# Sample-attention phase reworked: page-slot schedule, four turned-key buffers, per-bank softmax, early start of the output projection

A Trainium2 kernel in raw Bass, reviewed for correctness before it was run.

## The reference

~~~python
import functools
import jax, jax.numpy as jnp
from jax import lax
import numpy as np
D_MODEL = 2048
BATCH = 1
SEQ = 512
DEPTH = 1
DEC_BATCH = 8
DEC_SEQ = 4
PAST_LEN = 2048
PAGE_SIZE = 128
N_HEADS = 8
HEAD_DIM = 128
ATTN_WIDTH = N_HEADS * HEAD_DIM
N_KV_HEADS = 2
GROUP = N_HEADS // N_KV_HEADS
KV_WIDTH = N_KV_HEADS * HEAD_DIM
IDX_HEADS = 16
IDX_DIM = 64
TOPK_MAX = 256
QBLOCK = 128
ROPE_THETA = 10000.0
CONV_WIDTH = D_MODEL - ATTN_WIDTH
CONV_KERNEL = 31
D_FF = -(-8 * D_MODEL // (3 * 256)) * 256
EPS = 1e-6
SPLIT_SIZES = (ATTN_WIDTH, KV_WIDTH, KV_WIDTH, IDX_HEADS * IDX_DIM, IDX_DIM, IDX_HEADS, 2 * CONV_WIDTH)
IN_WIDTH = sum(SPLIT_SIZES)
kernel_name = 'dsa_conformer_hybrid_step'
def rms_norm(x, g):
    xf = x.astype(jnp.float32)
    y = xf * lax.rsqrt(jnp.mean(xf * xf, axis=-1, keepdims=True) + EPS)
    return (y * g.astype(jnp.float32)).astype(x.dtype)
def layer_norm(x, g, b):
    xf = x.astype(jnp.float32)
    mu = jnp.mean(xf, axis=-1, keepdims=True)
    xc = xf - mu
    y = xc * lax.rsqrt(jnp.mean(xc * xc, axis=-1, keepdims=True) + EPS)
    return (y * g.astype(jnp.float32) + b.astype(jnp.float32)).astype(x.dtype)
def rope(x, pos):
    half = x.shape[-1] // 2
    freqs = ROPE_THETA ** (-jnp.arange(half, dtype=jnp.float32) / half)
    ang = pos.astype(jnp.float32)[:, None] * freqs[None, :]
    cos = jnp.cos(ang)[:, None, :]
    sin = jnp.sin(ang)[:, None, :]
    xf = x.astype(jnp.float32)
    x1, x2 = xf[..., :half], xf[..., half:]
    return jnp.concatenate([x1 * cos - x2 * sin, x2 * cos + x1 * sin], axis=-1).astype(x.dtype)
def project(n, w_in, pos):
    B, T, _ = n.shape
    p = n @ w_in
    splits = np.cumsum(SPLIT_SIZES)[:-1].tolist()
    q, k, v, qi, ki, wi, u = jnp.split(p, splits, axis=-1)
    q = rope(q.reshape(B, T, N_HEADS, HEAD_DIM), pos)
    k = rope(k.reshape(B, T, N_KV_HEADS, HEAD_DIM), pos)
    v = v.reshape(B, T, N_KV_HEADS, HEAD_DIM)
    qi = rope(qi.reshape(B, T, IDX_HEADS, IDX_DIM), pos)
    ki = rope(ki.reshape(B, T, 1, IDX_DIM), pos)[:, :, 0]
    wi = wi * (IDX_HEADS ** -0.5)
    return q, k, v, qi, ki, wi, u
def indexer_scores(qi, wi, ki):
    dots = jnp.einsum('bqhd,bsd->bqhs', qi, ki, preferred_element_type=jnp.float32) * (IDX_DIM ** -0.5)
    return jnp.einsum('bqh,bqhs->bqs', wi.astype(jnp.float32), jax.nn.relu(dots))
def sparse_attend(q, k_sel, v_sel, valid):
    B, Q = q.shape[:2]
    qg = q.reshape(B, Q, N_KV_HEADS, GROUP, HEAD_DIM)
    s = jnp.einsum('bqkgd,bqskd->bqkgs', qg, k_sel, preferred_element_type=jnp.float32) * (HEAD_DIM ** -0.5)
    s = jnp.where(valid[:, :, None, None, :], s, -jnp.inf)
    p = jax.nn.softmax(s, axis=-1).astype(v_sel.dtype)
    o = jnp.einsum('bqkgs,bqskd->bqkgd', p, v_sel)
    return o.reshape(B, Q, ATTN_WIDTH)
_gather_rows = jax.vmap(lambda rows, idx: rows[idx])
def prompt_attention(q, k, v, qi, ki, wi):
    B, T = q.shape[:2]
    topk = min(TOPK_MAX, T // 4)
    key_pos = jnp.arange(T)
    def block(i):
        start = i * QBLOCK
        qb = lax.dynamic_slice_in_dim(q, start, QBLOCK, axis=1)
        qib = lax.dynamic_slice_in_dim(qi, start, QBLOCK, axis=1)
        wib = lax.dynamic_slice_in_dim(wi, start, QBLOCK, axis=1)
        qpos = start + jnp.arange(QBLOCK)
        sc = indexer_scores(qib, wib, ki)
        sc = jnp.where((key_pos[None, :] <= qpos[:, None])[None], sc, -jnp.inf)
        _, idx = lax.top_k(sc, topk)
        valid = idx <= qpos[None, :, None]
        return sparse_attend(qb, _gather_rows(k, idx), _gather_rows(v, idx), valid)
    out = lax.map(block, jnp.arange(T // QBLOCK))
    return out.transpose(1, 0, 2, 3).reshape(B, T, ATTN_WIDTH)
def sample_attention(q, k_new, v_new, qi, ki_new, wi, cache_k, cache_v, cache_idx_k, page_table):
    B, T = q.shape[:2]
    past = page_table.shape[1] * PAGE_SIZE
    L = past + T
    topk = min(TOPK_MAX, L // 4)
    ki_past = cache_idx_k[page_table].reshape(B, past, IDX_DIM)
    ki_all = jnp.concatenate([ki_past, ki_new.astype(ki_past.dtype)], axis=1)
    qpos = past + jnp.arange(T)
    sc = indexer_scores(qi, wi, ki_all)
    sc = jnp.where((jnp.arange(L)[None, :] <= qpos[:, None])[None], sc, -jnp.inf)
    _, idx = lax.top_k(sc, topk)
    valid = idx <= qpos[None, :, None]
    in_past = idx < past
    pidx = jnp.minimum(idx, past - 1)
    phys = page_table[jnp.arange(B)[:, None, None], pidx // PAGE_SIZE]
    slot = pidx % PAGE_SIZE
    nidx = jnp.clip(idx - past, 0, T - 1)
    k_sel = jnp.where(in_past[..., None, None], cache_k[phys, slot], _gather_rows(k_new, nidx))
    v_sel = jnp.where(in_past[..., None, None], cache_v[phys, slot], _gather_rows(v_new, nidx))
    return sparse_attend(q, k_sel, v_sel, valid)
def conformer_conv(u, conv_prev, conv_dw, conv_dw_bias, conv_ln_g, conv_ln_b):
    a, gate = jnp.split(u, 2, axis=-1)
    g = a * jax.nn.sigmoid(gate)
    buf = jnp.concatenate([conv_prev.astype(g.dtype), g], axis=1)
    y = lax.conv_general_dilated(buf, conv_dw[:, None, :].astype(buf.dtype), window_strides=(1,),
                                 padding='VALID', dimension_numbers=('NWC', 'WIO', 'NWC'),
                                 feature_group_count=CONV_WIDTH)
    y = jax.nn.silu(layer_norm(y + conv_dw_bias, conv_ln_g, conv_ln_b))
    return y, buf[:, -(CONV_KERNEL - 1):]
def hybrid_layer(x, pos, conv_prev, attend, norm_attn, w_in, conv_dw, conv_dw_bias, conv_ln_g, conv_ln_b,
                 w_out, norm_ffn, w_gate, w_up, w_down):
    n = rms_norm(x, norm_attn)
    q, k, v, qi, ki, wi, u = project(n, w_in, pos)
    a = attend(q, k, v, qi, ki, wi)
    c, conv_new = conformer_conv(u, conv_prev, conv_dw, conv_dw_bias, conv_ln_g, conv_ln_b)
    h = x + jnp.concatenate([a, c], axis=-1) @ w_out
    n2 = rms_norm(h, norm_ffn)
    h = h + (jax.nn.silu(n2 @ w_gate) * (n2 @ w_up)) @ w_down
    return h, k, v, ki, conv_new
def setup_inputs(seed: int = 0) -> dict:
    key = jax.random.key(seed)
    ks = jax.random.split(key, 20)
    f32 = jnp.float32
    n_pages = PAST_LEN // PAGE_SIZE
    n_pool = (DEC_BATCH * n_pages * 5) // 4
    def nrm(k, shape, s):
        return jax.random.normal(k, shape, f32) * s
    page_table = jax.random.permutation(ks[6], n_pool)[:DEC_BATCH * n_pages].reshape(DEC_BATCH, n_pages).astype(jnp.int32)
    return {
        'x_prompt': nrm(ks[0], (BATCH, SEQ, D_MODEL), 1.0),
        'x_sample': nrm(ks[1], (DEC_BATCH, DEC_SEQ, D_MODEL), 1.0),
        'cache_k': nrm(ks[2], (DEPTH, n_pool, PAGE_SIZE, N_KV_HEADS, HEAD_DIM), 1.0),
        'cache_v': nrm(ks[3], (DEPTH, n_pool, PAGE_SIZE, N_KV_HEADS, HEAD_DIM), 1.0),
        'cache_idx_k': nrm(ks[4], (DEPTH, n_pool, PAGE_SIZE, IDX_DIM), 1.0),
        'state_conv': nrm(ks[5], (DEPTH, DEC_BATCH, CONV_KERNEL - 1, CONV_WIDTH), 0.5),
        'page_table': page_table,
        'norm_attn': 1.0 + nrm(ks[7], (DEPTH, D_MODEL), 0.05),
        'w_in': nrm(ks[8], (DEPTH, D_MODEL, IN_WIDTH), D_MODEL ** -0.5),
        'conv_dw': nrm(ks[9], (DEPTH, CONV_KERNEL, CONV_WIDTH), CONV_KERNEL ** -0.5),
        'conv_dw_bias': nrm(ks[10], (DEPTH, CONV_WIDTH), 0.02),
        'conv_ln_g': 1.0 + nrm(ks[11], (DEPTH, CONV_WIDTH), 0.05),
        'conv_ln_b': nrm(ks[12], (DEPTH, CONV_WIDTH), 0.02),
        'w_out': nrm(ks[13], (DEPTH, D_MODEL, D_MODEL), D_MODEL ** -0.5),
        'norm_ffn': 1.0 + nrm(ks[14], (DEPTH, D_MODEL), 0.05),
        'w_gate': nrm(ks[15], (DEPTH, D_MODEL, D_FF), D_MODEL ** -0.5),
        'w_up': nrm(ks[16], (DEPTH, D_MODEL, D_FF), D_MODEL ** -0.5),
        'w_down': nrm(ks[17], (DEPTH, D_FF, D_MODEL), D_FF ** -0.5),
        'norm_final': 1.0 + nrm(ks[18], (D_MODEL,), 0.05),
    }
def reference(x_prompt, x_sample, cache_k, cache_v, cache_idx_k, state_conv, page_table,
              norm_attn, w_in, conv_dw, conv_dw_bias, conv_ln_g, conv_ln_b, w_out, norm_ffn,
              w_gate, w_up, w_down, norm_final):
    B, T = x_prompt.shape[:2]
    Bs, Ts = x_sample.shape[:2]
    past = page_table.shape[1] * PAGE_SIZE
    pos_p = jnp.arange(T, dtype=jnp.int32)
    pos_s = past + jnp.arange(Ts, dtype=jnp.int32)
    conv_zero = jnp.zeros((B, CONV_KERNEL - 1, CONV_WIDTH), x_prompt.dtype)
    hp, hs = x_prompt, x_sample
    kp, vp, ip, cp, kss, vss, iss, css = [], [], [], [], [], [], [], []
    for l in range(DEPTH):
        weights = (norm_attn[l], w_in[l], conv_dw[l], conv_dw_bias[l], conv_ln_g[l], conv_ln_b[l],
                   w_out[l], norm_ffn[l], w_gate[l], w_up[l], w_down[l])
        hp, k_, v_, i_, c_ = hybrid_layer(hp, pos_p, conv_zero, prompt_attention, *weights)
        kp.append(k_); vp.append(v_); ip.append(i_); cp.append(c_)
        attend_s = functools.partial(sample_attention, cache_k=cache_k[l], cache_v=cache_v[l],
                                     cache_idx_k=cache_idx_k[l], page_table=page_table)
        hs, k_, v_, i_, c_ = hybrid_layer(hs, pos_s, state_conv[l], attend_s, *weights)
        kss.append(k_); vss.append(v_); iss.append(i_); css.append(c_)
    y_prompt = rms_norm(hp, norm_final)
    y_sample = rms_norm(hs, norm_final)
    return (y_prompt, y_sample,
            jnp.stack(kp), jnp.stack(vp), jnp.stack(ip), jnp.stack(cp),
            jnp.stack(kss), jnp.stack(vss), jnp.stack(iss), jnp.stack(css))
_drawn_inputs = setup_inputs
def setup_inputs(seed=0):
    import zlib
    import numpy as np
    out = dict(_drawn_inputs(seed))
    spreads = {}
    factors = {'conv_dw_bias': 3.185, 'conv_ln_b': 6.484}
    for name, (base, spread) in spreads.items():
        noise = np.random.default_rng([zlib.crc32(name.encode()), seed]).standard_normal(out[name].shape)
        drawn = base * np.exp(spread * noise) if base else spread * noise
        out[name] = __import__('jax').numpy.asarray(drawn.astype(out[name].dtype))
    for name, factor in factors.items():
        out[name] = (out[name] * factor).astype(out[name].dtype)
    return out
~~~

## The kernel before

This version passed the check below.

Parts that the change does not touch are left out, as marked.

~~~python
from contextlib import ExitStack, contextmanager
import numpy as np
import concourse.bass as bass
from concourse import mybir
F32 = mybir.dt.float32
F32R = mybir.dt.float32r
BF16 = mybir.dt.bfloat16
I32 = mybir.dt.int32
ALU = mybir.AluOpType
ACT = mybir.ActivationFunctionType
AX = mybir.AxisListType
P = 128
D = 2048
SEQ = 512
B, T = 8, 4
NS = B * T
NT = SEQ + NS
HALF = NT // 2
KT = D // P
NH, NKV, HD = 8, 2, 128
GRP = NH // NKV
IH, ID = 16, 64
PAST, PAGE = 2048, 128
NPG = PAST // PAGE
CW_, CK = 1024, 31
CT = CW_ // P
DFF = 5632
EPS = 1e-6
KP_, KS_ = min(256, SEQ // 4), min(256, (PAST + T) // 4)
INVALID, TAKEN, MASKED = -3.0e38, -3.3e38, -1.0e30
ISCALE = float(ID) ** -0.5 * float(IH) ** -0.5
ASCALE = float(HD) ** -0.5
COL_Q, COL_K, COL_V, COL_QI, COL_KI = 0, 1024, 1280, 1536, 2560
COL_U = COL_KI + ID + IH
KIW = ID + IH
EARLY = 12
NA = 10
ND = CK - NA
CN = ND + 2
RING = 4
IB = 4
SLOTS, RSLOTS = 16, 12
SPP = 2
UK = 8
CH, CJ = 4, 11
DK = (6, 5)
P_QI = 0
P_U = P_QI + 4
P_Q = P_U + 8
P_K = P_Q + 4
P_V = P_K + 1
P_OUT = P_V + 1
P_FFN = P_OUT + KT // 2
P_CH = CJ + KT // 2
P_ALL = P_FFN + CH * P_CH
M_U, M_OUT, M_FFN, M_ALL = 2 * P_U + 1, 2 * P_OUT + 1, 2 * P_FFN + 1, 2 * P_ALL + 1
NCONST = 14
SEG = PAST // 4
SGW = SEG + NS
RB = 32
NB = SGW // RB
PAD = 16
NSK = PAST + NS
SW = [P * (i + 1) for i in range(4)]
SO = [0, 0, 256, 640]
BO = [0, 128, 384, 768]
# ... lines 67 to 72 left out
class Chain:
    def __init__(self, eng, sem):
        self.eng, self.sem, self.n, self.reg = eng, sem, 0, 0
    def link(self, ins):
        ins.then_inc(self.sem, 1)
        self.n += 1
        self.eng.wait_ge(self.sem, self.n + self.reg)
    @contextmanager
    def loop(self, start, end, per):
# ... lines 82 to 87 left out
def build(nc, a, o):
    with ExitStack() as ctx:
        def sem(name):
            return ctx.enter_context(nc.semaphore(name))
        base = -(-nc.sbuf_base // 32) * 32
        ctx.enter_context(nc.sbuf_tensor("fence", [P, 53194], F32))
# ... lines 94 to 162 left out
        tapS = at("tapS", [P, B, T, CK], F32, S0 + 17408)
        y2 = at("y2", [P, SEQ], F32, S0 + 21760)
        tap = at("tap", [P, 2, SEQ], F32, S0 + 49728)
        vT = at("vT", [P, NKV, NT], F32, S0 + 49728)
        kN = at("kN", [P, 5, 256], F32, S0 + 38848)
        mu = at("mu", [P, NT], F32, S0 + 21760)
        rl = at("rl", [P, NT], F32, S0 + 23936)
        sq = at("sq", [P, 2, NT], F32, S0 + 49728)
        pP = at("pP", [P, 3, SEQ], F32, S0 + 36672)
        pPT = at("pPT", [P, 2, 4, P], F32, S0 + 42816)
        ring_pages = at("ring_pages", [P, RSLOTS, 4, 256], F32, 0)
        own_pages = at("own_pages", [P, SLOTS - RSLOTS, 4, 256], F32, R0)
        kpT = at("kpT", [P, 2, NKV, 512], F32, R0 + 16384)
        pS = at("pS", [P, NSK], F32, S0 + 36672)
        pST = at("pST", [P, 17, P], F32, S0 + 44992)
        oS = at("oS", [P, 256], F32, S0 + 36672)
        h = at("h", [P, KT, NT], F32, S0)
        hidh = at("hidh", [P, CJ, NT], F32R, S0 + 34816)
        hidl = at("hidl", [P, CJ, NT], F32R, S0 + 58752)
        gt = at("gt", [P, NT], F32, S0 + 82688)
        ut = at("ut", [P, NT], F32, S0 + 84864)
        rstd2 = at("rstd2", [P, NT], F32, S0 + 87040)
        hg = at("hg", [P, KT, NT], F32, S0 + 34816)
        xTr = at("xTr", [P, 2, NT], F32, S0 + 69632)
        sq2 = at("sq2", [P, NT], F32, S0 + 73984)
# ... lines 188 to 193 left out
        ps = ctx.enter_context(nc.psum_tensor("ps", [P, 8, 512], F32))
# ... lines 195 to 254 left out
        NPOOL = ic.shape[0]
# ... lines 256 to 265 left out
        def row_banks(i):
            return flat[0:tok[i], D * (i % 2):D * (i % 2) + D]
        def pv_bank(kv):
            rows = ps[:, (4, 7)[kv], 0:P].rearrange("p (b v g t) -> p b v g t", b=4, v=NKV, g=GRP)
            return rows[:, :, kv, :, :].rearrange("p b g t -> p g b t")
        def mixed(x, kv, g):
            c0 = SEQ + 4 * T * g
            return x[:, GRP * kv:GRP * kv + GRP, c0:c0 + 4 * T].rearrange("p g (b t) -> p g b t", b=4)
        def rows_out(eng, dst, src, last, width, sem_done):
            eng.copy(dst[:, 0:4, :], src.rearrange("p (i d) -> p i d", i=4))
            eng.copy(dst[0:NS, 4, :], last).then_inc(sem_done, 1)
        def store_rows(eng, prompt, sample, src, sem_done):
            eng.dma_start(prompt.rearrange("(i p) d -> p i d", p=P), src[:, 0:4, :]).then_inc(sem_done, 16)
            eng.dma_start(sample, src[0:NS, 4, :]).then_inc(sem_done, 16)
        def index_pages(eng, b, g0, g1, landed):
            if b >= IB:
                eng.wait_ge(s_it, 2 * (b - IB + 1))
            with eng.Fori(g0, g1) as g:
                pg = eng.value_load(page[0:1, bass.ds(b * NPG + g, 1)], min_val=0, max_val=NPOOL - 1)
                eng.dma_start(idxN[:, b % IB, bass.ds(g, 1), :].rearrange("p a d -> p (a d)"),
                              ic[bass.ds(pg, 1), :, :].rearrange("a s d -> (a s) d")).then_inc(landed[b % IB], 16)
        def page_slot(n):
            s = n % SLOTS
            return ring_pages[:, s, :, :] if s < RSLOTS else own_pages[:, s - RSLOTS, :, :]
        def half_bank(q, kv):
            return 5 + (2 * q + kv) % 3
        def page_numbers(eng, g, k0, k1):
            at0 = [64 * g + NPG * (m % 4) + 4 * (m // 4) for m in range(16)]
            return [[eng.value_load(page[0:1, p + k:p + k + 1], min_val=0, max_val=NPOOL - 1) for k in range(k0, k1)]
                    for p in at0]
        def page_chunks(eng, k0, k1, landed):
            eng.wait_ge(s_page, 16)
            numbers = page_numbers(eng, 0, k0, k1)
            eng.wait_ge(s_mm, 2 * M_OUT)
            for n in range(64):
                g, v, s = n // 32, n // 16 % 2, n % SLOTS
                if n == 32:
                    numbers = page_numbers(eng, 1, k0, k1)
                if n == RSLOTS:
                    eng.wait_ge(s_mix, CT)
                if n >= SLOTS:
                    eng.wait_ge(s_chunk, 2 * (n - SLOTS + 1))
                for k in range(k0, k1):
                    eng.dma_start(page_slot(n)[:, k, :],
                                  (kc, vc)[v][bass.ds(numbers[n % 16][k - k0], 1), :, :].rearrange("a s d -> (a s) d")
                                  ).then_inc(landed[s], 16)
        @block.sync
        def _(sp):
            def load(u, src, k=UK, cols=P):
                if not u.first:
                    sp.wait_ge(s_lo, u.n - RING + 1)
                sp.dma_start(raw[:, u.slot, 0:k, 0:cols], src).then_inc(s_raw[u.slot], 16)
            def col(w, c, hf):
                return w[:, UK * hf:UK * hf + UK, bass.ds(c, P)]
            sp.dma_start(ident[:, :], a["c_ident"]).then_inc(s_vec, 16)
            sp.dma_start(vecA[:, :], a["norm_attn"][0].rearrange("(k p) -> k p", p=P)).then_inc(s_vec, 16)
            for i in range(5):
                sp.dma_start(xN[i][0:tok[i], :], x_rows[i]).then_inc(s_xn[i], 16)
# ... lines 324 to 338 left out
                index_pages(sp, b, NPG // 2, NPG, s_iks)
            with sp.Fori(1, 8) as i:
                conv_input(i)
            with sp.Fori(0, 4) as i:
                for q in range(4):
                    load(Unit(P_Q + i, q), col(w_in, COL_Q + 256 * i + P * (q // 2), q % 2))
            for q in range(8):
                load(Unit(P_K, q), col(w_in, COL_K + P * (q // 2), q % 2))
            page_chunks(sp, 0, SPP, s_pg)
            def residual(i, s):
                sp.dma_start(xTr[:, s, :], xT_dram[:, bass.ds(2 * i + s, 1), :].rearrange("p a n -> p (a n)")
                             ).then_inc(s_xr[s], 16)
            sp.wait_ge(s_chunk, 2 * (64 - SLOTS + RSLOTS))
            for q in range(4):
                load(Unit(P_OUT, q), col(w_out, P * (q // 2), q % 2))
            sp.wait_ge(s_sp[0], 32)
            sp.wait_ge(s_sp[1], 32)
            sp.wait_ge(s_gl, 4)
            for s in range(2):
                residual(0, s)
            with sp.Fori(1, 8) as i:
                for q in range(4):
                    load(Unit(P_OUT + i, q), col(w_out, 256 * i + P * (q // 2), q % 2))
                    if q % 2:
                        sp.wait_ge(s_ev, M_OUT + 2 * i + q // 2 - 1)
                        residual(i, q // 2)
            with sp.Fori(0, CH) as c:
# ... lines 366 to 388 left out
        def _(pool):
# ... lines 390 to 395 left out
            nc.gpsimd.memset(ones[:, :], 1.0).then_inc(s_pool, 1)
            nc.gpsimd.memset(qpad[:, :, :, :], 0.0).then_inc(s_pool, 1)
            nc.gpsimd.memset(stat[:, :], EPS).then_inc(s_pool, 1)
            pool.wait_ge(s_xn[4], 16)
            pool.dma_start(tab[:, :, :], a["c_rope"]).then_inc(s_const, 16)
# ... lines 401 to 483 left out
        def _(act):
# ... lines 485 to 525 left out
            nc.scalar.copy(vec[:, 16:56], ps[:, 4, 0:40]).then_inc(s_cc, 1)
            nc.scalar.copy(cw[:, :, :], ps[:, 5, 0:CT * CK].rearrange("p (c k) -> p c k", c=CT)).then_inc(s_cc, 1)
            for q in range(4, 6):
                hi(Unit(-1, 2 + q))
# ... lines 530 to 561 left out
            for c in range(CT):
                act.wait_ge(s_stt, c + 1)
                nc.scalar.copy(stT[:, c, :], ps[:, 4 + c % 4, 0:240]).then_inc(s_stc, 1)
            def sigmoid_gate(m):
                act.wait_ge(s_ev, m + 1)
                nc.scalar.activation(sg[:, :], sg[:, :], ACT.Sigmoid).then_inc(s_sg, 1)
            def state_rows(c):
                act.wait_ge(s_tt, c + 1)
                nc.scalar.copy(cout[:, bass.ds(c * P, P)], ps[0:CK - 1 + NS, 6, 0:P]).then_inc(s_co, 1)
            def tap_products(c, a0, a1):
                for k in range(a0, a1):
# ... lines 573 to 578 left out
                    nc.scalar.activation(dst, gbuf[:, ND + k:ND + k + SEQ], ACT.Copy,
                                         scale=cw[:, bass.ds(c, 1), ND + k]).then_inc(s_tap, 1)
            def conv_highs(i):
                act.wait_ge(s_tg, i)
# ... lines 583 to 609 left out
            for c in range(CT):
                act.wait_ge(s_yn, c + 1)
                nc.scalar.activation(y[:, c, :], y[:, c, :], ACT.Silu, bias=vec[:, 48 + c:49 + c],
                                     scale=vec[:, 40 + c:41 + c]).then_inc(s_ysl, 1)
            hi4(P_K)
            act.wait_ge(s_nt, 2)
# ... lines 616 to 618 left out
            for c in range(CT):
                nc.scalar.copy(xhi[:, 8 + c, :], y[:, c, :]).then_inc(s_yh, 1)
                if c == 1:
                    act.wait_ge(s_nt, 3)
                    rows_out(nc.scalar, vN, flat[:, 2048:3072], ps[0:NS, 6, 0:256], 256, s_nc)
            act.wait_ge(s_ko, 32)
            for x in range(32 + 3):
                if x < 32:
# ... lines 627 to 630 left out
                    nc.scalar.activation(pP[:, x % 3, 0:w], ps[:, (4, 5, 0, 1)[x % 4], 0:w], ACT.Exp,
                                         bias=stat[:, 24 + x % 4:25 + x % 4], scale=ASCALE,
                                         accum_out=stat[:, 28 + x % 4:29 + x % 4]).then_inc(s_p, 1)
                if 0 <= x - 2 < 32:
                    z = x - 2
                    act.wait_ge(s_pt, z + 1)
                    if z >= 2:
                        act.wait_ge(s_o, z - 1)
                    nb = z // 8 + 1
                    nc.scalar.copy(pPT[:, z % 2, 0:nb, :], ps[:, (6, 2)[z % 2], 0:P * nb].rearrange(
                        "p (k n) -> p k n", k=nb)).then_inc(s_pc, 1)
                if x >= 3 and (x - 3) % 4 == 3:
                    z = x - 3
                    act.wait_ge(s_o, z + 1)
                    h0, q0 = z % 8 - 3, P * (z // 8)
                    nc.scalar.copy(xhi[:, h0:h0 + 4, q0:q0 + P], ps[:, (7, 3)[z // 4 % 2], :].rearrange(
                        "p (k n) -> p k n", k=4)).then_inc(s_oh, 1)
            for g in range(2):
                for q in range(16 * g, 16 * g + 16):
                    act.wait_ge(s_chunk, 32 * g + 2 * q + 1)
                    if q >= 2:
                        act.wait_ge(s_ks, q // 2)
                    nc.scalar.copy(kpT[:, q % 2, 0, :], ps[:, half_bank(q, 0), :]).then_inc(s_kca, 1)
                act.wait_ge(s_gm, g + 1)
                if g == 0:
                    act.wait_ge(s_o, 32)
                else:
                    act.wait_ge(s_gt, 5)
                nc.scalar.activation(pS[:, :], score_row, ACT.Exp, bias=stat[:, 32:33], scale=ASCALE,
                                     accum_out=stat[:, 33:34]).then_inc(s_gp, 1)
                for c in range(5):
                    act.wait_ge(s_gt, 5 * g + c + 1)
                    if g == 1 and c == 0:
                        act.wait_ge(s_gl, 2)
                    if c < 4:
                        nc.scalar.copy(pST[:, 4 * c:4 * c + 4, :], ps[:, 5 + c % 2, :].rearrange(
                            "p (k n) -> p k n", k=4)).then_inc(s_gc, 1)
                    else:
                        nc.scalar.copy(pST[0:NS, 16, :], ps[0:NS, 5, 0:P]).then_inc(s_gc, 1)
                if g == 1:
                    hi4(P_V)
                act.wait_ge(s_chunk, 64 * g + 64)
                nc.scalar.copy(oS[:, :], ps[:, 7, 0:256]).then_inc(s_os, 1)
                act.wait_ge(s_ot, g + 1)
                for kv in range(NKV):
                    nc.scalar.copy(mixed(xhi, kv, g), pv_bank(kv)).then_inc(s_gh, 1)
            def square(j):
                act.wait_ge(s_h, j + 1)
                act.wait_ge(s_sqs, j + 1)
                nc.scalar.activation(halves(sq2[:, :]), tile_of(h, j), ACT.Square).then_inc(s_sqh, 1)
            with act.Fori(0, 8) as i:
                for s in range(2):
                    hi(Unit(P_OUT + i, 4 + 2 * s))
                    hi(Unit(P_OUT + i, 5 + 2 * s))
                    square(2 * i + s)
            act.wait_ge(s_mm, 2 * M_FFN)
            for k in range(KT):
                nc.scalar.copy(xhi[:, k, :], hg[:, k, :]).then_inc(s_n2h, 1)
            act.wait_ge(s_sums, 4)
            nc.scalar.activation(halves(rstd2[:, :]), ps[:, 4:6, 0:HALF], ACT.Sqrt, bias=stat[:, 0:1], scale=1.0 / D
                                 ).then_inc(s_sqrt, 1)
            def ffn_act(c, last):
                p0 = P_FFN + P_CH * c
                with act.Fori(0, CJ) as j:
                    hi(Unit(p0 + j, 4))
                    hi(Unit(p0 + j, 5))
                    act.wait_ge(s_ev, 2 * p0 + 2 * j + 2)
                    nc.scalar.activation(gt[:, :], gt[:, :], ACT.Silu).then_inc(s_silu, 1)
                    hi(Unit(p0 + j, 6))
                    hi(Unit(p0 + j, 7))
                    act.wait_ge(s_hm, CJ * c + j + 1)
                    nc.scalar.copy(tile_of(hidh, j), halves(ut[:, :])).then_inc(s_hh, 1)
                with act.Fori(0, 7 if last else 8) as i:
                    hi4(p0 + CJ + i)
# ... lines 705 to 707 left out
            for i in range(5):
# ... lines 709 to 711 left out
                nc.scalar.activation(junk2[0:tok[i], :], row_banks(i), ACT.Square,
                                     accum_out=stat[0:tok[i], 40 + i:41 + i]).then_inc(s_ys, 1)
                act.wait_ge(s_ys, 2 * i + 1)
                nc.scalar.activation(stat[0:tok[i], 48 + i:49 + i], stat[0:tok[i], 40 + i:41 + i], ACT.Sqrt,
                                     bias=stat[0:tok[i], 0:1], scale=1.0 / D).then_inc(s_ys, 1)
        @block.vector
        def _(dve):
            ve = nc.vector
            ch = Chain(dve, s_dve)
            def lo(u, cols=P):
                dve.wait_ge(s_hi, u.n + 1)
                ve.tensor_tensor(wlo[:, u.slot, :, 0:cols], raw[:, u.slot, :, 0:cols],
# ... lines 724 to 731 left out
            for n in range(20):
# ... lines 733 to 745 left out
                if n == 11:
                    dve.wait_ge(s_sqrt, 1)
                    ch.link(ve.reciprocal(stat[:, 16:21], stat[:, 16:21]))
                    for t in range(5):
                        ve.tensor_scalar(diag[0:tok[t], t, 0:tok[t]], ident[0:tok[t], 0:tok[t]],
                                         stat[0:tok[t], 16 + t:17 + t], None, ALU.mult).then_inc(s_rd, 1)
                if n == 10:
                    lo(Unit(-1, 4), KIW)
# ... lines 754 to 775 left out
            ve.tensor_tensor(rt2[32:64], acc(1, 0, 32), s2[32:64], ALU.mult)
            ve.tensor_tensor(halves(wT[:, :]), acc(1, 64, 80), rs2[0:16], ALU.mult).then_inc(s_ev, 1)
            dve.wait_ge(s_ev, 1)
            ch.link(ve.tensor_tensor(kiT[0:64, :], kiT[0:64, :], rt[0:64, :], ALU.add))
            ve.tensor_copy(kiT[64:128, :], kiT[0:64, :]).then_inc(s_proj, 1)
            def rope(dst, slot, m, before, cos, sin, width):
# ... lines 782 to 784 left out
                for p0 in range(0, P, r):
                    q0 = p0 + r if p0 // r % 2 == 0 else p0 - r
                    ins = ve.tensor_tensor(rt2[p0:p0 + r], acc(slot, q0, q0 + r), sin[p0:p0 + r], ALU.mult)
                ins.then_inc(s_ev, 1)
                dve.wait_ge(s_ev, m + 1)
                ve.tensor_tensor(dst, dst, rt2, ALU.add).then_inc(s_proj, 1)
            def pair(p, first, second, mid=None, lows=True):
                if lows:
                    lo(Unit(p, 4))
# ... lines 794 to 1000 left out
            dve.wait_ge(s_sums, 2)
            ve.tensor_scalar(halves(mu[:, :]), ps[:, 6:8, 0:HALF], 1.0 / CW_, None, ALU.mult).then_inc(s_mu, 1)
            topk_sample(R1, 2)
            R1 += 2
# ... lines 1005 to 1008 left out
            dve.wait_ge(s_sqrt, 2)
            ve.reciprocal(rl[:, :], rl[:, :]).then_inc(s_rl, 1)
            def join_lists():
                pair_lists()
# ... lines 1013 to 1029 left out
            for c in range(CT):
                dve.wait_ge(s_yh, c + 1)
                ve.tensor_tensor(xlo[:, 8 + c, :], y[:, c, :], xhi[:, 8 + c, :].bitcast(F32), ALU.subtract
                                 ).then_inc(s_mix, 1)
            for kv in range(NKV):
                last = ve.tensor_copy(
# ... lines 1036 to 1038 left out
            for x in range(32 + 4):
# ... lines 1040 to 1049 left out
                if 0 <= x - 1 < 32:
                    z = x - 1
                    dve.wait_ge(s_p, z + 1)
                    ch.link(ve.reciprocal(stat[:, 28 + z % 4:29 + z % 4], stat[:, 28 + z % 4:29 + z % 4]))
                    ve.tensor_scalar(pP[:, z % 3, 0:SW[z // 8]], pP[:, z % 3, 0:SW[z // 8]],
                                     stat[:, 28 + z % 4:29 + z % 4], None, ALU.mult).then_inc(s_pn, 1)
                if x >= 4 and (x - 4) % 4 == 3:
                    z = x - 4
                    dve.wait_ge(s_oh, z // 4 + 1)
                    h0, q0 = z % 8 - 3, P * (z // 8)
                    ve.tensor_tensor(xlo[:, h0:h0 + 4, q0:q0 + P],
                                     ps[:, (7, 3)[z // 4 % 2], :].rearrange("p (k n) -> p k n", k=4),
                                     xhi[:, h0:h0 + 4, q0:q0 + P].bitcast(F32), ALU.subtract).then_inc(s_ol, 1)
            for g in range(2):
                for q in range(16 * g, 16 * g + 16):
                    dve.wait_ge(s_chunk, 32 * g + 2 * q + 2)
                    if q >= 2:
                        dve.wait_ge(s_ks, q // 2)
                    ve.tensor_copy(kpT[:, q % 2, 1, :], ps[:, half_bank(q, 1), :]).then_inc(s_kcd, 1)
                dve.wait_ge(s_gb, g + 1)
                ch.link(ve.reduce_max(stat[:, 34:35], score_row, AX.X))
                ve.tensor_scalar(stat[:, 32:33], stat[:, 34:35], -ASCALE, None, ALU.mult).then_inc(s_gm, 1)
                dve.wait_ge(s_gp, g + 1)
                ch.link(ve.reciprocal(stat[:, 33:34], stat[:, 33:34]))
                ve.tensor_scalar(pS[:, :], pS[:, :], stat[:, 33:34], None, ALU.mult).then_inc(s_gn, 1)
                if g == 1:
                    dve.wait_ge(s_lo, 4 * P_V + 6)
                    for q in range(4):
                        lo(Unit(P_V, 4 + q))
                for kv in range(NKV):
                    dve.wait_ge(s_gh, 2 * g + kv + 1)
                    ve.tensor_tensor(mixed(xlo, kv, g), pv_bank(kv), mixed(xhi, kv, g).bitcast(F32),
                                     ALU.subtract).then_inc(s_gl, 1)
            ve.memset(sqa[:, :], 0.0).then_inc(s_sqs, 1)
            dve.wait_ge(s_sqs, 1)
            def residual(j, s, count):
                dve.wait_ge(s_xr[s], count)
                ve.tensor_tensor(tile_of(h, j), acc(s), halves(xTr[:, s, :]), ALU.add).then_inc(s_ev, 1)
                dve.wait_ge(s_ev, M_OUT + j + 1)
                ve.tensor_scalar(tile_of(hg, j), tile_of(h, j), vec[:, bass.ds(16 + j, 1)], None, ALU.mult
                                 ).then_inc(s_h, 1)
                dve.wait_ge(s_sqh, j + 1)
                ve.tensor_tensor(sqa[:, :], sqa[:, :], sq2[:, :], ALU.add).then_inc(s_sqs, 1)
                dve.wait_ge(s_sqs, j + 2)
            with dve.Fori(0, 8) as i:
                pair(P_OUT + i, lambda: residual(2 * i, 0, 16 * i + 16), lambda: residual(2 * i + 1, 1, 16 * i + 16))
# ... lines 1096 to 1101 left out
            def ffn_dve(c, last):
                p0 = P_FFN + P_CH * c
                def up(j):
                    ve.tensor_tensor(halves(ut[:, :]), acc(1), r22, ALU.mult).then_inc(s_ev, 1)
                    dve.wait_ge(s_ev, 2 * (p0 + j) + 3)
                    dve.wait_ge(s_silu, CJ * c + j + 1)
                    ve.tensor_tensor(ut[:, :], ut[:, :], gt[:, :], ALU.mult).then_inc(s_hm, 1)
# ... lines 1109 to 1112 left out
                with dve.Fori(0, CJ) as j:
                    pair(p0 + j,
                         lambda: ve.tensor_tensor(halves(gt[:, :]), acc(0), r22, ALU.mult).then_inc(s_ev, 1),
                         lambda: up(j))
                def add(j, s):
                    ve.tensor_tensor(tile_of(h, j), acc(s), tile_of(h, j), ALU.add).then_inc(s_ev, 1)
                with dve.Fori(0, 7 if last else 8) as i:
                    pair(p0 + CJ + i, lambda: add(2 * i, 0), lambda: add(2 * i + 1, 1))
# ... lines 1121 to 1136 left out
        def _(pe):
            te = nc.tensor
            def unit(u, slot, hf, k=UK, k0=0, cols=P, xh=xhi, xl=xlo, as_ready=None, t0=0, t1=None):
                pe.wait_ge(s_lo, u.n + 1)
                for t in range(t0, t1 or k):
                    if as_ready is not None:
                        pe.wait_ge(as_ready, k0 + t + 1)
                    for w, x in ((whi, xh), (whi, xl), (wlo, xh)):
                        for half in range(2):
# ... lines 1146 to 1149 left out
                if t == k - 1:
                    ins.then_inc(s_mm, 1)
            def tile(p, s, as_ready=None):
                if not (isinstance(p, int) and p == 0 and s == 0):
                    pe.wait_ge(s_ev, 2 * p + s)
                for hf in range(2):
                    unit(Unit(p, 2 * s + hf), s, hf, k0=UK * hf, as_ready=as_ready)
# ... lines 1157 to 1159 left out
            pe.wait_ge(s_vec, 16 * 2)
            te.transpose(ps[:, 0, 0:16], vecA[:, :], ident[0:16, 0:16]).then_inc(s_ct, 1)
            def x_rows_turned(n0, n1):
                for n in range(n0, min(n1, 20)):
# ... lines 1164 to 1231 left out
            for b in range(B):
# ... lines 1233 to 1244 left out
                for c in range(3):
# ... lines 1246 to 1248 left out
                    if c < 2:
                        te.matmul(ps[:, 6 + n % 2, :], qiS[:, b, :, :, :].rearrange("p r h t -> p (r h t)"),
                                  idxT[:, b % 2, 4 * c:4 * c + 4, :].rearrange("p k n -> p (k n)"),
                                  start=True, stop=True).then_inc(s_dt, 1)
                    else:
                        te.matmul(ps[0:64, 6 + n % 2, 0:NS], qiS[0:64, b, 0, :, :].rearrange("p h t -> p (h t)"),
                                  kiT[0:64, SEQ:NT], start=True, stop=True).then_inc(s_dt, 1)
                    if n >= 1:
                        head_sum(n - 1)
# ... lines 1258 to 1268 left out
            def new_state(c):
                pe.wait_ge(s_tg, c + 1)
                if not (isinstance(c, int) and c == 0):
                    pe.wait_ge(s_co, c)
                te.transpose(ps[:, 6, 0:P], tg[:, :], ident[:, :]).then_inc(s_tt, 1)
            pair(P_U)
            with pe.Fori(1, CT) as i:
# ... lines 1276 to 1291 left out
            for c in range(CT):
                pe.wait_ge(s_sqd, c + 1)
                for half in range(2):
                    ins = te.matmul(ps[:, 4 + half, 0:HALF], ones[:, :], sq[:, c % 2, HALF * half:HALF * half + HALF],
                                    start=(c == 0), stop=(c == CT - 1))
                ins.then_inc(s_sqm, 1) if c < CT - 1 else ins.then_inc(s_sums, 1)
            pair(P_Q + 3)
            pair(P_K)
# ... lines 1300 to 1310 left out
            tile(P_V, 1)
            pe.wait_ge(s_ev, M_OUT)
            pe.wait_ge(s_nc, 2)
            in_rows(vT)
            pe.wait_ge(s_bias, 1)
            pe.wait_ge(s_nc, 3)
            for x in range(32 + 3):
                if x < 32:
# ... lines 1319 to 1324 left out
                    te.matmul(ps[:, bank, 0:w], qT[:, hh, P * i:P * i + P], kT[:, hh // GRP, 0:w],
                              start=False, stop=True).then_inc(s_s, 1)
                if 0 <= x - 2 < 32:
                    z = x - 2
# ... lines 1329 to 1335 left out
                if x >= 3:
# ... lines 1337 to 1341 left out
                    for k in range(i + 1):
                        ins = te.matmul(ps[:, (7, 3)[z // 4 % 2], P * (z % 4):P * (z % 4) + P],
                                        vN[:, k, P * (hh // GRP):P * (hh // GRP) + P], pPT[:, z % 2, k, :],
                                        start=(k == 0), stop=(k == i))
                    ins.then_inc(s_o, 1)
            pe.wait_ge(s_bias, 2)
            pe.wait_ge(s_qp, 1)
            pe.wait_ge(s_ol, 8)
            def keys(q):
                n = 32 * (q // 16) + q % 16
                pe.wait_ge(s_pg[n % SLOTS], 16 * SPP * (n // SLOTS + 1))
                pe.wait_ge(s_pgp[n % SLOTS], 16 * (4 - SPP) * (n // SLOTS + 1))
                for kv in range(NKV):
                    if kv == 0 and q >= 2:
                        pe.wait_ge(s_kcd, q - 1)
                    if kv == 1 and q >= 1:
                        pe.wait_ge(s_kca, q)
                    for k in range(4):
                        ins = te.transpose(ps[:, half_bank(q, kv), P * k:P * k + P],
                                           page_slot(n)[:, k, P * kv:P * kv + P], ident[:, :])
                    ins.then_inc(s_chunk, 1)
            for g in range(2):
                if g == 1:
                    pe.wait_ge(s_gl, 2)
                    pe.wait_ge(s_gc, 5)
                for c in range(5):
                    w = SEG if c < 4 else NS
                    r0, c0 = NS * min(c, 3), SEG * (c // 4)
                    te.matmul(ps[:, c, 0:w], rowsel[r0:r0 + NS, g, :], biasS[r0:r0 + NS, c0:c0 + w], start=True,
                              stop=False, skip_group_check=True)
                for q in range(16 * g, 16 * g + 16, 2):
                    keys(q)
                    keys(q + 1)
                    c = q % 16 // 4
                    for kv in range(NKV):
                        for u in range(2):
                            pe.wait_ge((s_kca, s_kcd)[kv], q + u + 1)
                            b = (q + u) % 4
                            ins = te.matmul(ps[32 * b:32 * b + 32, c, :], qpad[:, 4 * g + b, kv, :], kpT[:, u, kv, :],
                                            start=False, stop=True, skip_group_check=True)
                    ins.then_inc(s_ks, 1)
                for kv in range(NKV):
                    for b in range(4):
                        ins = te.matmul(ps[32 * b:32 * b + 32, 4, 0:NS], qpad[:, 4 * g + b, kv, :], kT[:, kv, SEQ:NT],
                                        start=False, stop=True, skip_group_check=True)
                ins.then_inc(s_gb, 1)
                pe.wait_ge(s_gn, g + 1)
                for c in range(5):
                    if c >= 2:
                        pe.wait_ge(s_gc, 5 * g + c - 1)
                    if c < 4:
                        for k in range(4):
                            ins = te.transpose(ps[:, 5 + c % 2, P * k:P * k + P],
                                               pS[:, P * (4 * c + k):P * (4 * c + k) + P], ident[:, :])
                    else:
                        ins = te.transpose(ps[0:NS, 5, 0:P], pS[:, PAST:NSK], ident[:, :])
                    ins.then_inc(s_gt, 1)
                pe.wait_ge(s_gc, 5 * g + 5)
                for c in range(4):
                    n0 = 32 * g + 16 + 4 * c
                    for n in range(n0, n0 + 4):
                        pe.wait_ge(s_pg[n % SLOTS], 16 * SPP * (n // SLOTS + 1))
                        pe.wait_ge(s_pgp[n % SLOTS], 16 * (4 - SPP) * (n // SLOTS + 1))
                    for k in range(4):
                        for b in range(4):
                            ins = te.matmul(ps[32 * b:32 * b + 32, 7, 0:256], pST[:, 4 * c + k, 32 * b:32 * b + 32],
                                            page_slot(n0 + b)[:, k, :], start=(c == 0 and k == 0), stop=False,
                                            skip_group_check=True)
                    if c == 3:
                        for b in range(4):
                            ins = te.matmul(ps[32 * b:32 * b + 32, 7, 0:256], pST[0:NS, 16, 32 * b:32 * b + 32],
                                            vN[0:NS, 4, :], start=False, stop=True, skip_group_check=True)
                    ins.then_inc(s_chunk, 8)
                pe.wait_ge(s_os, g + 1)
                for kv in range(NKV):
                    ins = te.transpose(ps[:, (4, 7)[kv], 0:P], oS[:, P * kv:P * kv + P], ident[:, :])
                ins.then_inc(s_ot, 1)
            pe.wait_ge(s_gl, 4)
            pe.wait_ge(s_mix, CT)
            with pe.Fori(0, 8) as i:
                pair(P_OUT + i)
            pe.wait_ge(s_sqs, KT + 1)
            for half in range(2):
                ins = te.matmul(ps[:, 4 + half, 0:HALF], ones[:, :], sqa[:, HALF * half:HALF * half + HALF],
                                start=True, stop=True)
            ins.then_inc(s_sums, 1)
            def ffn_pe(c, first):
                p0 = P_FFN + P_CH * c
                if first:
                    tile(p0, 0, as_ready=s_n2)
                    tile(p0, 1)
                with pe.Fori(1 if first else 0, CJ) as j:
                    pair(p0 + j)
                with pe.Fori(0, 8) as i:
                    for s in range(2):
                        pe.wait_ge(s_ev, 2 * (p0 + CJ + i) + s)
                        for hf in range(2):
                            pe.wait_ge(s_hid, CJ * c + (DK[0] if hf == 0 else CJ))
                            unit(Unit(p0 + CJ + i, 2 * s + hf), s, hf, k=DK[hf], k0=DK[0] * hf, xh=hidh, xl=hidl)
            ffn_pe(0, True)
            with pe.Fori(1, CH) as c:
                ffn_pe(c, False)
            pe.wait_ge(s_ev, M_ALL)
            for i in range(5):
                if i >= 2:
# ... lines 1447 to 1452 left out
_INS = ['x_prompt', 'x_sample', 'cache_k', 'cache_v', 'cache_idx_k', 'state_conv', 'page_table', 'norm_attn', 'w_in',
        'conv_dw', 'conv_dw_bias', 'conv_ln_g', 'conv_ln_b', 'w_out', 'norm_ffn', 'w_gate', 'w_up', 'w_down',
        'norm_final']
_OUTS = [('y_prompt', (1, SEQ, D)), ('y_sample', (B, T, D)), ('k_prompt', (1, 1, SEQ, NKV, HD)),
# ... lines 1457 to 1459 left out
def constants():
    f32 = np.float32
    pos = np.concatenate([np.arange(SEQ), np.tile(PAST + np.arange(T), B)]).astype(f32)
# ... lines 1463 to 1483 left out
def kernel(**inputs):
# ... lines 1485 to 1488 left out
    for name, v in [(n, np.ascontiguousarray(inputs[n])) for n in _INS] + list(constants().items()):
        arrays[f"in_{name}"] = v
        a[name] = nc.dram_tensor(f"in_{name}", v.shape, mybir.dt.from_np(v.dtype), kind="ExternalInput").ap()
    for name, shape in _OUTS:
        o[name] = nc.dram_tensor(f"out_{name}", shape, F32, kind="ExternalOutput").ap()
    a['xT_dram'] = nc.dram_tensor("xT_dram", (D, NT), F32, kind="Internal").ap()
# ... lines 1495 to 1498 left out
~~~

## The change

The change shortens the decode-attention phase and its hand-over to the output projection. Turned keys get four buffers instead of two, the row maximum and the exponentials run bank by bank, and the softmax division moves from the weights to the attention output. The last value chunks go to a separate `late_pages` area and the others are shifted so that the weight-staging memory comes free in stages. Weights of the output projection can then be loaded, split and multiplied with the finished convolution half while attention is still ending.

~~~diff
--- before.py
+++ after.py
@@ -171,9 +171,10 @@
         pP = at("pP", [P, 3, SEQ], F32, S0 + 36672)
         pPT = at("pPT", [P, 2, 4, P], F32, S0 + 42816)
         ring_pages = at("ring_pages", [P, RSLOTS, 4, 256], F32, 0)
         own_pages = at("own_pages", [P, SLOTS - RSLOTS, 4, 256], F32, R0)
-        kpT = at("kpT", [P, 2, NKV, 512], F32, R0 + 16384)
+        late_pages = at("late_pages", [P, 4, 4, 256], F32, S0)
+        kpT = [at("kpT0", [P, 2, NKV, 512], F32, R0 + 16384), at("kpT1", [P, 2, NKV, 512], F32, S0 + 54336)]
         pS = at("pS", [P, NSK], F32, S0 + 36672)
         pST = at("pST", [P, 17, P], F32, S0 + 44992)
         oS = at("oS", [P, 256], F32, S0 + 36672)
         h = at("h", [P, KT, NT], F32, S0)
@@ -284,10 +285,14 @@
                 pg = eng.value_load(page[0:1, bass.ds(b * NPG + g, 1)], min_val=0, max_val=NPOOL - 1)
                 eng.dma_start(idxN[:, b % IB, bass.ds(g, 1), :].rearrange("p a d -> p (a d)"),
                               ic[bass.ds(pg, 1), :, :].rearrange("a s d -> (a s) d")).then_inc(landed[b % IB], 16)
         def page_slot(n):
-            s = n % SLOTS
+            if n >= 60:
+                return late_pages[:, n - 60, :, :]
+            s = n % SLOTS if n < 48 else n - 44
             return ring_pages[:, s, :, :] if s < RSLOTS else own_pages[:, s - RSLOTS, :, :]
+        def turned_keys(q, kv):
+            return kpT[q % 4 // 2][:, q % 2, kv, :]
         def half_bank(q, kv):
             return 5 + (2 * q + kv) % 3
         def page_numbers(eng, g, k0, k1):
             at0 = [64 * g + NPG * (m % 4) + 4 * (m // 4) for m in range(16)]
@@ -296,20 +301,22 @@
         def page_chunks(eng, k0, k1, landed):
             eng.wait_ge(s_page, 16)
             numbers = page_numbers(eng, 0, k0, k1)
             eng.wait_ge(s_mm, 2 * M_OUT)
-            for n in range(64):
-                g, v, s = n // 32, n // 16 % 2, n % SLOTS
+            for n in list(range(48)) + list(range(60, 64)) + list(range(48, 60)):
+                g, v = n // 32, n // 16 % 2
                 if n == 32:
                     numbers = page_numbers(eng, 1, k0, k1)
                 if n == RSLOTS:
                     eng.wait_ge(s_mix, CT)
-                if n >= SLOTS:
+                if SLOTS <= n < 48:
                     eng.wait_ge(s_chunk, 2 * (n - SLOTS + 1))
+                elif 48 <= n < 60:
+                    eng.wait_ge(s_chunk, 2 * (n - 12 + 1))
                 for k in range(k0, k1):
                     eng.dma_start(page_slot(n)[:, k, :],
                                   (kc, vc)[v][bass.ds(numbers[n % 16][k - k0], 1), :, :].rearrange("a s d -> (a s) d")
-                                  ).then_inc(landed[s], 16)
+                                  ).then_inc(landed[n % SLOTS], 16)
         @block.sync
         def _(sp):
             def load(u, src, k=UK, cols=P):
                 if not u.first:
@@ -347,11 +354,11 @@
             page_chunks(sp, 0, SPP, s_pg)
             def residual(i, s):
                 sp.dma_start(xTr[:, s, :], xT_dram[:, bass.ds(2 * i + s, 1), :].rearrange("p a n -> p (a n)")
                              ).then_inc(s_xr[s], 16)
-            sp.wait_ge(s_chunk, 2 * (64 - SLOTS + RSLOTS))
+            sp.wait_ge(s_chunk, 2 * 36)
             for q in range(4):
-                load(Unit(P_OUT, q), col(w_out, P * (q // 2), q % 2))
+                load(Unit(P_OUT, q), col(w_out, P * (q // 2), (1 - q, q % 2)[q // 2]))
             sp.wait_ge(s_sp[0], 32)
             sp.wait_ge(s_sp[1], 32)
             sp.wait_ge(s_gl, 4)
             for s in range(2):
@@ -644,34 +651,39 @@
                     act.wait_ge(s_o, z + 1)
                     h0, q0 = z % 8 - 3, P * (z // 8)
                     nc.scalar.copy(xhi[:, h0:h0 + 4, q0:q0 + P], ps[:, (7, 3)[z // 4 % 2], :].rearrange(
                         "p (k n) -> p k n", k=4)).then_inc(s_oh, 1)
+            def weights_copied(g, c):
+                act.wait_ge(s_gt, 5 * g + c + 1)
+                if c < 4:
+                    nc.scalar.copy(pST[:, 4 * c:4 * c + 4, :], ps[:, 5 + c % 3, :].rearrange("p (k n) -> p k n", k=4)
+                                   ).then_inc(s_gc, 1)
+                else:
+                    nc.scalar.copy(pST[0:NS, 16, :], ps[0:NS, 6, 0:P]).then_inc(s_gc, 1)
+            act.wait_ge(s_o, 32)
             for g in range(2):
                 for q in range(16 * g, 16 * g + 16):
                     act.wait_ge(s_chunk, 32 * g + 2 * q + 1)
-                    if q >= 2:
-                        act.wait_ge(s_ks, q // 2)
-                    nc.scalar.copy(kpT[:, q % 2, 0, :], ps[:, half_bank(q, 0), :]).then_inc(s_kca, 1)
+                    if q >= 4:
+                        act.wait_ge(s_ks, q // 4)
+                    nc.scalar.copy(turned_keys(q, 0), ps[:, half_bank(q, 0), :]).then_inc(s_kca, 1)
                 act.wait_ge(s_gm, g + 1)
-                if g == 0:
-                    act.wait_ge(s_o, 32)
-                else:
+                if g == 1:
                     act.wait_ge(s_gt, 5)
-                nc.scalar.activation(pS[:, :], score_row, ACT.Exp, bias=stat[:, 32:33], scale=ASCALE,
-                                     accum_out=stat[:, 33:34]).then_inc(s_gp, 1)
                 for c in range(5):
-                    act.wait_ge(s_gt, 5 * g + c + 1)
-                    if g == 1 and c == 0:
-                        act.wait_ge(s_gl, 2)
-                    if c < 4:
-                        nc.scalar.copy(pST[:, 4 * c:4 * c + 4, :], ps[:, 5 + c % 2, :].rearrange(
-                            "p (k n) -> p k n", k=4)).then_inc(s_gc, 1)
-                    else:
-                        nc.scalar.copy(pST[0:NS, 16, :], ps[0:NS, 5, 0:P]).then_inc(s_gc, 1)
+                    w = SEG if c < 4 else NS
+                    nc.scalar.activation(pS[:, SEG * c:SEG * c + w], ps[:, c, 0:w], ACT.Exp, bias=stat[:, 32:33],
+                                         scale=ASCALE, accum_out=stat[:, 40 + c:41 + c]).then_inc(s_gp, 1)
+                    if c >= 2:
+                        weights_copied(g, c - 2)
+                weights_copied(g, 3)
+                weights_copied(g, 4)
                 if g == 1:
+                    act.wait_ge(s_chunk, 2 * 52)
                     hi4(P_V)
                 act.wait_ge(s_chunk, 64 * g + 64)
-                nc.scalar.copy(oS[:, :], ps[:, 7, 0:256]).then_inc(s_os, 1)
+                act.wait_ge(s_gn, g + 1)
+                nc.scalar.activation(oS[:, :], ps[:, 7, 0:256], ACT.Copy, scale=stat[:, 33:34]).then_inc(s_os, 1)
                 act.wait_ge(s_ot, g + 1)
                 for kv in range(NKV):
                     nc.scalar.copy(mixed(xhi, kv, g), pv_bank(kv)).then_inc(s_gh, 1)
             def square(j):
@@ -1059,28 +1071,38 @@
                     h0, q0 = z % 8 - 3, P * (z // 8)
                     ve.tensor_tensor(xlo[:, h0:h0 + 4, q0:q0 + P],
                                      ps[:, (7, 3)[z // 4 % 2], :].rearrange("p (k n) -> p k n", k=4),
                                      xhi[:, h0:h0 + 4, q0:q0 + P].bitcast(F32), ALU.subtract).then_inc(s_ol, 1)
+            def bank_maximum(g, c):
+                dve.wait_ge(s_ks, 4 * g + c + 1)
+                ve.reduce_max(stat[:, 53 + c:54 + c], ps[:, c, :], AX.X)
             for g in range(2):
                 for q in range(16 * g, 16 * g + 16):
                     dve.wait_ge(s_chunk, 32 * g + 2 * q + 2)
-                    if q >= 2:
-                        dve.wait_ge(s_ks, q // 2)
-                    ve.tensor_copy(kpT[:, q % 2, 1, :], ps[:, half_bank(q, 1), :]).then_inc(s_kcd, 1)
+                    if q >= 4:
+                        dve.wait_ge(s_ks, q // 4)
+                    ve.tensor_copy(turned_keys(q, 1), ps[:, half_bank(q, 1), :]).then_inc(s_kcd, 1)
+                    if q % 4 == 1 and q % 16 > 4:
+                        bank_maximum(g, q % 16 // 4 - 1)
+                bank_maximum(g, 3)
                 dve.wait_ge(s_gb, g + 1)
-                ch.link(ve.reduce_max(stat[:, 34:35], score_row, AX.X))
+                ch.link(ve.reduce_max(stat[:, 57:58], ps[:, 4, 0:NS], AX.X))
+                ch.link(ve.reduce_max(stat[:, 34:35], stat[:, 53:58], AX.X))
                 ve.tensor_scalar(stat[:, 32:33], stat[:, 34:35], -ASCALE, None, ALU.mult).then_inc(s_gm, 1)
-                dve.wait_ge(s_gp, g + 1)
-                ch.link(ve.reciprocal(stat[:, 33:34], stat[:, 33:34]))
-                ve.tensor_scalar(pS[:, :], pS[:, :], stat[:, 33:34], None, ALU.mult).then_inc(s_gn, 1)
+                dve.wait_ge(s_gp, 5 * g + 5)
+                ch.link(ve.reduce_sum(stat[:, 33:34], stat[:, 40:45], AX.X))
+                ve.reciprocal(stat[:, 33:34], stat[:, 33:34]).then_inc(s_gn, 1)
                 if g == 1:
                     dve.wait_ge(s_lo, 4 * P_V + 6)
-                    for q in range(4):
+                    dve.wait_ge(s_chunk, 2 * 56)
+                    for q in range(2):
                         lo(Unit(P_V, 4 + q))
                 for kv in range(NKV):
                     dve.wait_ge(s_gh, 2 * g + kv + 1)
                     ve.tensor_tensor(mixed(xlo, kv, g), pv_bank(kv), mixed(xhi, kv, g).bitcast(F32),
                                      ALU.subtract).then_inc(s_gl, 1)
+            for q in range(2, 4):
+                lo(Unit(P_V, 4 + q))
             ve.memset(sqa[:, :], 0.0).then_inc(s_sqs, 1)
             dve.wait_ge(s_sqs, 1)
             def residual(j, s, count):
                 dve.wait_ge(s_xr[s], count)
@@ -1368,38 +1390,39 @@
                     w = SEG if c < 4 else NS
                     r0, c0 = NS * min(c, 3), SEG * (c // 4)
                     te.matmul(ps[:, c, 0:w], rowsel[r0:r0 + NS, g, :], biasS[r0:r0 + NS, c0:c0 + w], start=True,
                               stop=False, skip_group_check=True)
-                for q in range(16 * g, 16 * g + 16, 2):
-                    keys(q)
-                    keys(q + 1)
-                    c = q % 16 // 4
+                for c in range(4):
+                    q0 = 16 * g + 4 * c
+                    for q in range(q0, q0 + 4):
+                        keys(q)
                     for kv in range(NKV):
-                        for u in range(2):
-                            pe.wait_ge((s_kca, s_kcd)[kv], q + u + 1)
-                            b = (q + u) % 4
-                            ins = te.matmul(ps[32 * b:32 * b + 32, c, :], qpad[:, 4 * g + b, kv, :], kpT[:, u, kv, :],
-                                            start=False, stop=True, skip_group_check=True)
+                        for b in range(4):
+                            pe.wait_ge((s_kca, s_kcd)[kv], q0 + b + 1)
+                            ins = te.matmul(ps[32 * b:32 * b + 32, c, :], qpad[:, 4 * g + b, kv, :],
+                                            turned_keys(q0 + b, kv), start=False, stop=True, skip_group_check=True)
                     ins.then_inc(s_ks, 1)
                 for kv in range(NKV):
                     for b in range(4):
                         ins = te.matmul(ps[32 * b:32 * b + 32, 4, 0:NS], qpad[:, 4 * g + b, kv, :], kT[:, kv, SEQ:NT],
                                         start=False, stop=True, skip_group_check=True)
                 ins.then_inc(s_gb, 1)
-                pe.wait_ge(s_gn, g + 1)
                 for c in range(5):
-                    if c >= 2:
-                        pe.wait_ge(s_gc, 5 * g + c - 1)
+                    pe.wait_ge(s_gp, 5 * g + c + 1)
+                    if c >= 3:
+                        pe.wait_ge(s_gc, 5 * g + c - 2)
                     if c < 4:
                         for k in range(4):
-                            ins = te.transpose(ps[:, 5 + c % 2, P * k:P * k + P],
+                            ins = te.transpose(ps[:, 5 + c % 3, P * k:P * k + P],
                                                pS[:, P * (4 * c + k):P * (4 * c + k) + P], ident[:, :])
                     else:
-                        ins = te.transpose(ps[0:NS, 5, 0:P], pS[:, PAST:NSK], ident[:, :])
+                        ins = te.transpose(ps[0:NS, 6, 0:P], pS[:, PAST:NSK], ident[:, :])
                     ins.then_inc(s_gt, 1)
-                pe.wait_ge(s_gc, 5 * g + 5)
+                pe.wait_ge(s_gc, 5 * g + 3)
                 for c in range(4):
                     n0 = 32 * g + 16 + 4 * c
+                    if c == 3:
+                        pe.wait_ge(s_gc, 5 * g + 5)
                     for n in range(n0, n0 + 4):
                         pe.wait_ge(s_pg[n % SLOTS], 16 * SPP * (n // SLOTS + 1))
                         pe.wait_ge(s_pgp[n % SLOTS], 16 * (4 - SPP) * (n // SLOTS + 1))
                     for k in range(4):
@@ -1411,15 +1434,20 @@
                         for b in range(4):
                             ins = te.matmul(ps[32 * b:32 * b + 32, 7, 0:256], pST[0:NS, 16, 32 * b:32 * b + 32],
                                             vN[0:NS, 4, :], start=False, stop=True, skip_group_check=True)
                     ins.then_inc(s_chunk, 8)
+                if g == 1:
+                    pe.wait_ge(s_mix, CT)
+                    pe.wait_ge(s_ev, 2 * P_OUT)
+                    unit(Unit(P_OUT, 0), 0, 0, k0=UK)
                 pe.wait_ge(s_os, g + 1)
                 for kv in range(NKV):
                     ins = te.transpose(ps[:, (4, 7)[kv], 0:P], oS[:, P * kv:P * kv + P], ident[:, :])
                 ins.then_inc(s_ot, 1)
             pe.wait_ge(s_gl, 4)
-            pe.wait_ge(s_mix, CT)
-            with pe.Fori(0, 8) as i:
+            unit(Unit(P_OUT, 1), 0, 1, k0=0)
+            tile(P_OUT, 1)
+            with pe.Fori(1, 8) as i:
                 pair(P_OUT + i)
             pe.wait_ge(s_sqs, KT + 1)
             for half in range(2):
                 ins = te.matmul(ps[:, 4 + half, 0:HALF], ones[:, :], sqa[:, HALF * half:HALF * half + HALF],
~~~

## The check

The check is the build for the chip, then a run in the instruction-level simulator with its race detector on. The run must end, and the outputs must be finite and agree with the reference within bounds. The ways it can end:

A. it passes
B. a data race: two accesses to the same memory (SBUF, PSUM or DRAM) that nothing orders, a PSUM bank conflict among them
C. a semaphore race: a wait that different increments can meet, or an increment or clear that is not ordered with a wait and can change what the wait sees
D. deadlock or hang: instructions wait on each other for ever, whether the build finds the cycle, the simulator stops, or the run times out
E. NaN or inf turns up in an output or on the way
F. wrong values: finite, but they differ from the reference by more than the check allows
G. a read of memory that was never written or still holds another tile's data, or an access out of bounds
H. the build refuses the kernel: no space, an operand or instruction that the hardware rules do not allow, or a check of the builder such as low-precision accumulation
I. the chip stops the program with an error

## The review, before the run

**Key buffers and `s_ks`.** `turned_keys` cycles through four buffers by `q % 4`. `s_ks` now rises once per bank, four times per group. Copy `q` waits `s_ks >= q // 4`, so q=4 waits for the matmuls of c=0 and q=16 waits for 4. This is safe and does not deadlock, because the first four copies have no such wait. Banks 5..7 keep their three-way rotation, guarded by `s_kcd >= q-1` and `s_kca >= q`.

**Per-bank softmax.** `bank_maximum` runs at q%16 = 5, 9, 13 and after the loop, each time behind `s_ks >= 4g+c+1`. It never reads a bank that PE is writing. The unlinked maxima are covered by the later `ch.link` on the same in-order engine, a pattern the old rope code already used. `s_gp` rises five per group, and its waits are `5g+c+1` and `5g+5`.

**Weight transposes.** Banks are 5, 6, 7, 5, 6. c=3 waits `s_gc >= 5g+1` and c=4 waits `5g+2`. The value product in bank 7 waits `5g+3`, and its last chunk waits `5g+5`. ACT interleaves its exponentials and copies without a cycle.

**`oS` and `pS`.** They share bytes. ACT waits for `s_gt`, and for `s_ot` before group 1, so reuse is ordered. Scaling `oS` by `stat[:, 33:34]` waits for `s_gn`, and the partitions match.

**Projection start.** `(1 - q, q % 2)[q // 2]` gives halves 1, 0, 0, 1. That matches `k0=UK` first and `k0=0` second, provided the hidden start flag follows `hf`. If raw, whi and wlo are ring slots 0–3, 4–7 and 8–11, they come free at `s_chunk` 72, 104 and 112, which are the waits written.

**Memory.** Chunks 48..59 go to slots 4..15, and `2 * (n - 12 + 1)` proves that chunk n-12 was consumed. `late_pages` at `S0` and `kpT1` at `S0 + 54336` lie over allocations that are not shown. By size, `S0` looks like the dead `y` or `qT`. `stat` must have at least 58 columns.

**Least trusted: page-landing semaphores.** The slot moved but the semaphore did not: `landed[n % SLOTS]`. Chunks 44 and 60 therefore both use `s_pg[12]` and `s_pgp[12]`. The same holds for 45/61, 46/62 and 47/63.

Before the change, chunk 60 waited for `s_chunk >= 90`. That proved chunk 44 had been consumed, so its count was complete.

Now the issue order is 0..47, then 60..63, and 60..63 match neither branch of the new wait. The last wait ahead of them is chunk 47's `s_chunk >= 64`, which marks the end of group 0 and says nothing about chunks 44..47 landing. Chunks 44..47 wait for 58, 60, 62 and 64, and all four are met by the single increment from 56 to 64. The DMAs of 44..47 and 60..63 are therefore issued back to back.

PE waits for chunk 44 with `16 * SPP * (n // SLOTS + 1)` = 96 on `s_pg[12]`. Earlier chunks give 64, chunk 44 adds 32, and chunk 60 can add another 32 at the same time. The 96 can be met by a mix of the two chunks' increments. The Trainium skill's page "DMA: Bandwidth & Descriptors" describes this case: two DMAs in flight on one semaphore let a wait pass before the first has landed, and one issuing queue does not order completions. The Pool half has the same fault on `s_pgp`.

Separate destination bytes do not help, because the wait itself is ambiguous. The old code gave every in-flight slot its own semaphore (`s_raw[u.slot]`, `s_xn[i]`, `s_xr[s]`). Chunks 48..59 remain safe: chunk 48 waits for 74, and chunk 32 on the same semaphore is consumed at 66.

The remaining doubt is whether the detector treats DMAs of one queue as completing in order.

Chances: A 21%, B 9%, C 60%, D 2%, E 1%, F 3%, G 2%, H 2%, I 0%.

Forecast: C

## The result

The version failed with a semaphore race.

~~~text
SemaphoreRace: PE (I-10239) waits for semaphore $201 s_pg12 >= 96, which can be met by SP (I-1385) (incremented it to 80), SP (I-1390) (incremented it to 96) and also by SP (I-1424) (incremented it to 112), SP (I-1425) (incremented it to 128): on hardware the wait may pass after either.
~~~

## Why

**The lines.** Chunks 60..63 got new destination bytes through `late_pages` and an earlier place in the issue order: `for n in list(range(48)) + list(range(60, 64)) + list(range(48, 60)):`. Their completion counter stayed `landed[n % SLOTS]`, and PE still waits on `s_pg[n % SLOTS]`. Chunk 60 therefore shares `s_pg[12]` with chunk 44.

**The arithmetic.** SP issues two quarter-chunk DMAs per chunk (`SPP = 2`), so each chunk adds 32. On `s_pg[12]`:

- chunk 12 brings it to 32;
- chunk 28 brings it to 64;
- chunk 44 brings it to 80 and 96;
- chunk 60 brings it to 112 and 128.

PE's wait for chunk 44 comes from `keys(28)`, where n = 32 + 12. Its target is `16 * SPP * (n // SLOTS + 1)` = 16 · 2 · 3 = 96. The message names this wait and these four increments: 80 and 96 are chunk 44's, 112 and 128 chunk 60's.

**Why nothing orders them.** `SLOTS <= n < 48` makes chunks 44..47 wait for `s_chunk` of 58, 60, 62 and 64. Group 0's last value step raises `s_chunk` from 56 to 64, which meets all four. Chunks 60..63 match neither branch of the new condition, so SP issues them straight after chunk 47. Nothing between requires chunk 44 to have landed or been read. PE's wait for 96 can then be met while both chunks are in flight, by increments of either.

**Why the old version passed.** There chunk 60 waited for `2 * (n - SLOTS + 1)` = 90. `s_chunk` reaches 90 only when both halves of chunk 44 are transposed (64 + 26), which is after PE's wait for 96 has passed.

**What is not the cause.** Chunks 48..59 are ordered. Chunk 48 waits for 74, while chunk 32, its predecessor on `s_pg[0]`, is consumed at 66; the gap is the same up to chunk 59 (96 against 88). The key buffers, the per-bank softmax and the projection start do not enter into this message.

**Repair.** None is shown. Two small ones fit the evidence, both not run:

1. Issue the chunks in natural order. Chunk 59's wait is `2 * (59 - 12 + 1)` = 96, so chunk 47 is consumed before chunk 60 is issued. This truly orders the increments, but gives up the early fetch. Giving 60..63 the old wait `2 * (n - SLOTS + 1)` in their present place would order them too, but would also hold back 48..59 behind it.
2. Give chunks 60..63 four landing semaphores of their own on SP and four on the Pool side. Their wait becomes `16 * SPP` on SP's and `16 * (4 - SPP)` on Pool's. This keeps the early fetch and removes the ambiguity. No existing slot semaphore can be borrowed instead without a wait, since chunks 32..47 may be pending on all sixteen.

**Not settled.** The message names only `s_pg12`. By the same lines 13..15 and the `s_pgp` half have the fault too, but no run shows it. It is also not shown whether eight more semaphores are available, whether the bytes under `late_pages` and `kpT1` are dead at that time, or whether another fault lies behind this one.

## On a chip

It could do harm: PE might transpose part of slot 12 while it still holds chunk 28's values, giving wrong scores without an error. This rests on the Trainium skill's page "DMA: Bandwidth & Descriptors", which reports stale reads on trn2 when two DMAs in flight share one semaphore; how often this kernel would hit it is not shown.

## The review in hindsight

The review forecast C and named the cause, down to the semaphore and the target of 96. The deciding step was to keep the two resources apart: "The slot moved but the semaphore did not: `landed[n % SLOTS]`." It then walked the new issue order and asked what the last wait before chunk 60 proves: "the end of group 0 and says nothing about chunks 44..47 landing".

It also compared with the old wait of 90 and saw what that wait had guaranteed besides the free slot. It dismissed the tempting excuse in a sentence: "Separate destination bytes do not help, because the wait itself is ambiguous."

The doubt it left open, whether the detector takes DMAs of one queue as completing in order, is answered by the message: both pairs of increments come from SP. No real flaw shows in the part that decided the case.

## What to carry to other kernels

A wait that frees a buffer may also be what keeps two DMAs apart on one completion semaphore. When a prefetch is given new bytes so that this wait can go, check the semaphore separately: list every increment on it in issue order, and for each target show that the first DMA not counted in it cannot be issued before either the wait has passed or all the DMAs counted in it have landed. The queue of one engine does not order the completions of its DMAs, so a wait meant for some transfers must not be one that another transfer, in flight beside them, can help to meet.
